# A change to a kernel

A Trainium2 kernel in raw Bass. Each change is traced through the code before it is run; then its result is given, and at the end why.

## The inputs

From the reference program:

~~~python
D_MODEL = 1024
BATCH = 1
SEQ = 2048
DEPTH = 1
D_CONV = D_MODEL
CONV_WIDTH = 3
HEAD_DIM = 64
N_HEADS = D_MODEL // HEAD_DIM
N_KV_HEADS = 2
GROUP = N_HEADS // N_KV_HEADS
D_ATTN = N_HEADS * HEAD_DIM
D_KV = N_KV_HEADS * HEAD_DIM
WINDOW = 128
BLOCK = WINDOW
ROPE_THETA = 10000.0
RMS_EPS = 1e-6
SPLITS = (D_CONV, D_CONV, D_CONV, D_CONV, D_ATTN, D_KV, D_KV, D_ATTN, D_MODEL, D_MODEL)
D_IN = int(sum(SPLITS))
SPLIT_IDX = [int(s) for s in np.cumsum(SPLITS)[:-1]]
kernel_name = "hybrid_shortconv_swa_sink_gated_merge"
_drawn_inputs = setup_inputs
def setup_inputs(seed: int = 0) -> dict:
    key = jax.random.key(seed)
    ks = jax.random.split(key, 10)
    f32 = jnp.float32
    x = jax.random.normal(ks[0], (BATCH, SEQ, D_MODEL), f32)
    g_pre = 1.0 + 0.05 * jax.random.normal(ks[1], (DEPTH, D_MODEL), f32)
    g_post = 1.0 + 0.05 * jax.random.normal(ks[2], (DEPTH, D_MODEL), f32)
    w_in = jax.random.normal(ks[3], (DEPTH, D_MODEL, D_IN), f32) * D_MODEL ** -0.5
    w_conv = jax.random.normal(ks[4], (DEPTH, CONV_WIDTH, D_CONV), f32) * CONV_WIDTH ** -0.5
    sinks = 0.5 * jax.random.normal(ks[5], (DEPTH, N_HEADS), f32)
    w_proj_conv = jax.random.normal(ks[6], (DEPTH, D_CONV, D_MODEL), f32) * D_CONV ** -0.5
    w_proj_attn = jax.random.normal(ks[7], (DEPTH, D_ATTN, D_MODEL), f32) * D_ATTN ** -0.5
    w_out = jax.random.normal(ks[8], (DEPTH, D_MODEL, D_MODEL), f32) * D_MODEL ** -0.5
    return {"x": x, "g_pre": g_pre, "g_post": g_post, "w_in": w_in, "w_conv": w_conv,
            "sinks": sinks, "w_proj_conv": w_proj_conv, "w_proj_attn": w_proj_attn, "w_out": w_out}
def setup_inputs(seed=0):
    import zlib
    import numpy as np
    out = dict(_drawn_inputs(seed))
    spreads = {}
    factors = {'sinks': 8.0}
    for name, (base, spread) in spreads.items():
        noise = np.random.default_rng([zlib.crc32(name.encode()), seed]).standard_normal(out[name].shape)
        drawn = base * np.exp(spread * noise) if base else spread * noise
        out[name] = __import__('jax').numpy.asarray(drawn.astype(out[name].dtype))
    for name, factor in factors.items():
        out[name] = (out[name] * factor).astype(out[name].dtype)
    return out
~~~

## The kernel

This version passes the check below. Parts that the changes do not touch are left out, as marked.

~~~python
from contextlib import ExitStack
import numpy as np
import concourse.bass as bass
from concourse import mybir
F32 = mybir.dt.float32
F32R = mybir.dt.float32r
ACT = mybir.ActivationFunctionType
ALU = mybir.AluOpType
P = 128
SEQ, D = 2048, 1024
KT = D // P
T = 512
NQ = SEQ // T
TT = T // P
HEADS, HD, KVH = 16, 64, 2
UNIT_HEADS = 4
GROUPS = HEADS // UNIT_HEADS
# ... lines 18 to 24 stand in the diff
def build(nc, x, wjobs, g_pre, g_post, w_conv, sinks, tables, masks, out):
    ctx = ExitStack()
    with ctx:
# ... lines 28 to 31 left out
        def sem(name):
            return ctx.enter_context(nc.semaphore(name))
# ... lines 34 to 36 left out
        m_hi = sbuf("m_hi", [P, KT, T], F32R)
        m_lo = sbuf("m_lo", [P, KT, T], F32R)
        za = sbuf("za", [P, KT, T])
        gates = sbuf("gates", [P, 2 * KT, T])
        ga, gb = gates[:, 0:KT, :], gates[:, KT:2 * KT, :]
# ... lines 42 to 49 left out
        ident = sbuf("ident", [P, P])
        gpre = sbuf("gpre", [P, D])
        taps = sbuf("taps", [P, KT, 3])
        sink = sbuf("sink", [P, HEADS])
        halo = sbuf("halo", [P, KT, 2])
# ... lines 55 to 62 left out
        mean = sbuf("mean", [P, 2 * TT])
        msq = sbuf("msq", [P, 2 * TT])
        rstd = sbuf("rstd", [P, 2 * TT])
# ... lines 66 to 71 stand in the diff
        c_u = work[:, 3 * T:4 * T + 2]
        xs = gpost = work[:, 0:D]
        v_raw = gb[:, 0, :]
        rot = [gb[:, 1 + i, :] for i in range(2)]
        qr = [gb[:, (3, 6)[i], :] for i in range(2)]
        silu_tmp = [gb[:, 4 + i, :] for i in range(2)]
# ... lines 78 to 83 stand in the diff
        s_ps = psum("s_ps", [P, UNIT_HEADS, 2 * P])
        t_ps = psum("t_ps", [P, KT, P])
        o_ps = psum("o_ps", [P, UNIT_HEADS, P])
        v_ps = psum("v_ps", [P, TT, KVH, HD])
# ... lines 88 to 93 stand in the diff
        w_loaded = [sem(f"w_loaded{i}") for i in range(2)]
        w_hi_ready = sem("w_hi_ready")
# ... lines 96 to 102 stand in the diff
        x_rstd = sem("x_rstd")
        x_normed = sem("x_normed")
        h_transposed = sem("h_transposed")
# ... lines 106 to 109 left out
        rot_ready = sem("rot_ready")
        rot_scaled = sem("rot_scaled")
        roped = sem("roped")
        rope_hi = sem("rope_hi")
        rope_lo = sem("rope_lo")
# ... lines 115 to 117 left out
        gate_sig = sem("gate_sig")
# ... lines 119 to 135 left out
        halo_in = sem("halo_in")
        tap_done = sem("tap_done")
        z_sig = sem("z_sig")
        ua_mixed = sem("ua_mixed")
        ua_hi_ready = sem("ua_hi_ready")
        ua_ready = sem("ua_ready")
# ... lines 142 to 145 left out
        tail_loaded = sem("tail_loaded")
        y_transposed = sem("y_transposed")
        y_mean = sem("y_mean")
        y_msq = sem("y_msq")
        y_rstd = sem("y_rstd")
# ... lines 151 to 177 stand in the diff
            sp.dma_start(sink[:, :], sinks.broadcast_to([P, HEADS])).then_inc(consts_loaded, 16)
            def load_pair(q, pair, nxt):
                for k in range(2):
                    sp.wait_ge(w_lo_ready, done(q, pair, k))
                    sp.dma_start(w_raw[:, k, :], wjobs[2 * nxt + k]).then_inc(w_loaded[k], 16)
            def loads(q, first, end):
                with sp.Fori(first, end) as pair:
                    load_pair(q, pair, pair + 1)
            def load_rope(q):
# ... lines 187 to 192 stand in the diff
                    with sp.Fori(0, TT) as t:
                        load_pair(q, YA + 2 * t, YA + 2 * t + 1)
                        sp.wait_ge(ua_ready, KT * (q + 1))
                        sp.wait_ge(h_transposed, TT * (q + 1) + t)
                        sp.dma_start(xs, x[bass.ds((q + 1) * T + t * P, P), :]).then_inc(xs_loaded, 16)
                        load_pair(q, YA + 2 * t + 1, YA + 2 * t + 2)
                    load_pair(q, Y, Y + 1)
                sp.wait_ge(m_ready, KT * (q + 1))
                if not last:
                    sp.wait_ge(h_transposed, TT * (q + 2))
                sp.dma_start(x_last, x[bass.ds(q * T, T), :].rearrange("(t p) d -> p t d", p=P)).then_inc(tail_loaded, 16)
# ... lines 204 to 211 stand in the diff
                quarter(q, False)
# ... lines 213 to 222 stand in the diff
                        pe.wait_ge(w_lo_ready, done(q, pair, k) - 1 + kt // (KT // 2))
                    if kt == KT - 1 and tiles is not None:
                        pe.wait_ge(tiles, per_quarter * (q + 1))
                    for n, (w, moving) in enumerate(((w_lo[k], hi), (w_hi[k], lo), (w_hi[k], hi))):
                        ins = nc.tensor.matmul(gemm[k][:, :], w[:, kt, :], moving[:, kt, :],
                                               start=kt == 0 and n == 0, stop=kt == KT - 1 and n == 2)
                    if kt % (KT // 2) == KT // 2 - 1:
                        ins.then_inc(half_job, 1)
            def jobs(q, first, end, *operand):
                with pe.Fori(first, end) as pair:
                    for k in range(2):
                        job(q, pair, k, *operand)
            h, m = (h_hi, h_lo), (m_hi, m_lo)
            ub = (qu[:, 0:HEADS:2, :], qu[:, 1:HEADS:2, :])
            def transpose_h(ready, src, dst, read=0):
                pe.wait_ge(x_normed, ready)
                if read:
                    pe.wait_ge(h_ready, read)
                for c in range(KT):
                    ins = nc.tensor.transpose(dst[:, c, :], src[:, c * P:(c + 1) * P], ident[:, :])
# ... lines 243 to 249 stand in the diff
                    for part in (1, 0):
                        ins = nc.tensor.matmul(s_ps[:, head, :], qu[:, UNIT_HEADS * g + head, b * P:(b + 1) * P],
                                               kk[:, g // 2, part, b * P:(b + 2) * P], start=part == 1, stop=part == 0)
                ins.then_inc(scores_ready, 1)
            def transpose_p(q, u):
                pe.wait_ge(probs_ready, unit(q, u))
                for part in range(2):
                    for head in range(UNIT_HEADS):
                        ins = nc.tensor.transpose(t_ps[:, UNIT_HEADS * part + head, :],
                                                  prob[u % 2][:, head, part * P:(part + 1) * P], ident[:, :])
                ins.then_inc(pt_ready, 1)
            def values(q, u):
# ... lines 262 to 267 left out
                for n in range(4):
                    part, pt = n // 2, (pt_lo, pt_hi)[n % 2][u % 2]
# ... lines 270 to 295 stand in the diff
                    else:
                        with pe.Fori(0, TT // 2) as i:
                            job(q, first + 2 * i, 0, *operand)
                            job(q, first + 2 * i, 1, *operand)
                            job(q, first + 2 * i + 1, 0, *operand)
# ... lines 301 to 319 stand in the diff
        @block.scalar
        def _(act):
            def copy(dst, src):
                return nc.scalar.activation(dst, src, ACT.Copy)
            def rotate(q, pair, k):
                act.wait_ge(half_job, done(q, pair, k))
                for a in range(4):
                    b = a ^ 1
                    ins = copy(rot[k][32 * b:32 * b + 32, :], gemm[k][32 * a:32 * a + 32, :])
                ins.then_inc(rot_ready, 1)
            def q_hi(q, n, k, head):
                act.wait_ge(roped, q * ROPED + n + 1)
                copy(qu[0:HD, head, :], qr[k][0:HD, :])
                copy(qu[HD:P, head + 1, :], qr[k][HD:P, :]).then_inc(rope_hi, 1)
            def exps(q, u, k):
                act.wait_ge(negmax_ready, unit(q, u))
                for head in range(UNIT_HEADS):
                    nc.scalar.activation(prob[k][:, head, :], prob[k][:, head, :], ACT.Exp,
                                         bias=negmax[:, k, head:head + 1], accum_out=rowsum[:, k, head:head + 1])
                nc.scalar.activation(sinkd[:, k, :], sinkd[:, k, :], ACT.Exp).then_inc(exp_done, 1)
            def split_p(q, u, k):
                act.wait_ge(pt_ready, unit(q, u))
                copy(pt_hi[k], t_flat.rearrange("p (a n) -> p a n", a=2)).then_inc(pt_hi_ready, 1)
            def move_o(q, u):
                act.wait_ge(o_ready, unit(q, u))
                copy(otmp[0:HD, :, :], o_ps[HD:P, 0:UNIT_HEADS:2, :])
                copy(otmp[HD:P, :, :], o_ps[0:HD, 1:UNIT_HEADS:2, :]).then_inc(o_moved, 1)
            def ub_hi(q, u, b, g):
                act.wait_ge(ub_gated, unit(q, u))
                copy(qu[:, UNIT_HEADS * g:UNIT_HEADS * (g + 1):2, bass.ds(b * P, P)], att[:, :, :])\
                    .then_inc(ub_hi_ready, 1)
            def merge_sigmoid(row):
                nc.scalar.activation(gates[:, row, :], gates[:, row, :], ACT.Sigmoid).then_inc(merge_sig, 1)
            def yb_hi(q, tile):
                act.wait_ge(merged, q * KT + tile + 1)
                act.wait_ge(half_job, done(q, YB, 0))
                copy(m_hi[:, tile, :], gb[:, tile, :]).then_inc(m_hi_ready, 1)
            def input_squares(n):
                act.wait_ge(xs_loaded, 16 * (n - TT + 1))
                act.wait_ge(h_ready, n)
                nc.scalar.activation(t_flat, xs, ACT.Square, scale=D ** -0.5, accum_out=mean[:, 0:1]).then_inc(x_mean, 1)
# ... lines 361 to 367 stand in the diff
                for g in range(KVH):
                    for half in range(2):
                        ins = copy(kk[HD * half:HD * (half + 1), g, 0, P:P + T], qr[0][HD * g:HD * (g + 1), :])
# ... lines 371 to 419 stand in the diff
                            merge_sigmoid(row + tile)
                            if evac:
                                yb_hi(q, tile)
                    else:
                        with act.Fori(0, TT // 2) as i:
                            n = TT * (q + 1) + (first - YA) // 2 + i
                            for k in range(4):
# ... lines 427 to 431 left out
                                if k == 2:
                                    input_hi(n, (first - YA) // 2 + i, t_ps[:, :, :])
                with act.Fori(0, KT // 2) as i:
# ... lines 435 to 454 stand in the diff
        @block.vector
        def _(dve):
            def mult(dst, a, b):
                return nc.vector.tensor_tensor(dst, a, b, ALU.mult)
            def minus(dst, a, b):
                return nc.vector.tensor_tensor(dst, a, b, ALU.subtract)
            def split_weights(loads, k):
                dve.wait_ge(w_loaded[k], 16 * loads)
                for half in range(2):
                    lo, hi = half * KT // 2, (half + 1) * KT // 2
# ... lines 465 to 467 left out
            def next_weights(q, pair, k):
                dve.wait_ge(half_job, done(q, pair, k))
                split_weights(freed(q, pair) + 1, k)
            def add_rope(q, pair, k, n):
                dve.wait_ge(rot_ready, q * ROPED + n + 1)
                mult(qr[k], gemm[k][:, :], rope[:, 0, :]).then_inc(bank_free[k], 1)
            def finish_rope(q, pair, k, n):
                dve.wait_ge(rot_scaled, q * ROPED + n + 1)
                dve.wait_ge(bank_free[k], freed(q, pair))
                nc.vector.tensor_add(qr[k], qr[k], rot[k]).then_inc(roped, 1)
            def q_lo(q, n, k, head):
                dve.wait_ge(rope_hi, q * ROPED + n + 1)
                minus(qu[HD:P, head, :], qr[k][0:HD, :], f32(qu[0:HD, head, :]))
                minus(qu[0:HD, head + 1, :], qr[k][HD:P, :], f32(qu[HD:P, head + 1, :])).then_inc(rope_lo, 1)
# ... lines 482 to 497 left out
            def denominators(q, u, k):
                dve.wait_ge(exp_done, unit(q, u))
                nc.vector.tensor_add(denom[:, k, :], rowsum[:, k, :], sinkd[:, k, :]).then_inc(denom_ready, 1)
                dve.wait_ge(denom_ready, unit(q, u))
                nc.vector.reciprocal(rden[:, k, :], denom[:, k, :]).then_inc(rden_ready, 1)
            def split_p(q, u, k):
                dve.wait_ge(pt_hi_ready, unit(q, u))
                minus(pt_lo[k], t_flat.rearrange("p (a n) -> p a n", a=2), f32(pt_hi[k])).then_inc(pt_lo_ready, 1)
# ... lines 506 to 514 left out
            def ub_lo(q, u, b, g):
                dve.wait_ge(ub_hi_ready, unit(q, u))
                row, cols = UNIT_HEADS * g, bass.ds(b * P, P)
                minus(qu[:, row + 1:row + UNIT_HEADS:2, cols], att[:, :, :], f32(qu[:, row:row + UNIT_HEADS:2, cols]))\
                    .then_inc(ub_ready, 1)
# ... lines 520 to 523 left out
            def input_lo(n, t, src):
                dve.wait_ge(h_hi_ready, n + 1)
                minus(h_lo[:, :, bass.ds(t * P, P)], src, f32(h_hi[:, :, bass.ds(t * P, P)])).then_inc(h_ready, 1)
            def merge_a(q, pair, k, tile):
                next_weights(q, pair, k)
                dve.wait_ge(merge_sig, 2 * KT * q + tile + 1)
                mult(ga[:, tile, :], gemm[k][:, :], ga[:, tile, :]).then_inc(bank_free[k], 1)
            def merge_b(q, pair, k, tile):
                next_weights(q, pair, k)
                dve.wait_ge(merge_sig, 2 * KT * q + KT + tile + 1)
                mult(gb[:, tile, :], gemm[k][:, :], gb[:, tile, :]).then_inc(bank_free[k], 1)
                dve.wait_ge(bank_free[k], freed(q, pair))
# ... lines 536 to 542 stand in the diff
                dve.wait_ge(rope_loaded, 16 * (q + 1))
                add_rope(q, KV, 0, 0)
                finish_rope(q, KV, 0, 0)
                next_weights(q, KV, 1)
                dve.wait_ge(rope_hi, q * ROPED + 1)
                for g in range(KVH):
                    own = slice(HD * g, HD * (g + 1))
                    for half in range(2):
# ... lines 551 to 631 stand in the diff
                            for k in range(2):
                                merge(q, first + i, k, 2 * i + k)
# ... lines 634 to 642 left out
                if last:
                    with dve.Fori(Y, PAIRS - 1) as pair:
                        for k in range(2):
                            next_weights(q, pair, k)
                else:
# ... lines 648 to 671 stand in the diff
        @block.gpsimd
        def _(pool):
            def split_weights(before, k):
                for half in range(2):
                    lo, hi = half * KT // 2, (half + 1) * KT // 2
                    pool.wait_ge(w_hi_ready, before + half + 1)
                    nc.gpsimd.tensor_tensor(w_lo[k][:, lo:hi, :],
                                            w_raw[:, k, lo * P:hi * P].rearrange("p (c n) -> p c n", n=P),
                                            f32(w_hi[k][:, lo:hi, :]), ALU.subtract).then_inc(w_lo_ready, 1)
            def next_weights(q, pair, k):
                split_weights(done(q, pair, k) + 2, k)
            def next_pairs(q, first, end):
                with pool.Fori(first, end) as pair:
                    for k in range(2):
                        next_weights(q, pair, k)
            def scale_rot(q, n, k):
                pool.wait_ge(rot_ready, q * ROPED + n + 1)
                nc.gpsimd.tensor_tensor(rot[k], rot[k], rope[:, 1, :], ALU.mult).then_inc(rot_scaled, 1)
            def normalise(q, u, k):
                pool.wait_ge(rden_ready, unit(q, u))
                nc.gpsimd.tensor_tensor(prob[k], prob[k],
                                        rden[:, k, :].unsqueeze(2).broadcast_to([P, UNIT_HEADS, 2 * P]),
                                        ALU.mult).then_inc(probs_ready, 1)
            def inverse_root(column, n, mean_sem, msq_sem, rstd_sem):
                cols = slice(column, column + 1)
                pool.wait_ge(mean_sem, n + 1)
# ... lines 698 to 726 stand in the diff
                    with pool.Fori(0, TT) as t:
                        next_weights(q, YA + 2 * t, 0)
                        inverse_root(0, TT * (q + 1) + t, x_mean, x_msq, x_rstd)
                        next_weights(q, YA + 2 * t, 1)
# ... lines 731 to 736 stand in the diff
            nc.gpsimd.memset(root_consts[:, 1:2], EPS).then_inc(root_consts_set, 1)
            pool.wait_ge(root_consts_set, 1)
            for t in range(TT):
# ... lines 740 to 745 stand in the diff
def weight_tiles(w_in, w_proj_conv, w_proj_attn, w_out):
# ... lines 747 to 753 stand in the diff
    w = np.concatenate(cols, axis=1)
    return np.ascontiguousarray(w.reshape(KT, P, JOBS, P).transpose(2, 1, 0, 3).reshape(JOBS, P, D))
# ... lines 756 to 785 left out
~~~

## The check

Each version is built for the chip and then run in the instruction-level simulator with its race detector on. The run must end, and the outputs must be finite and agree with the reference within bounds. A version can fail by a data race, a semaphore race, a deadlock, NaN or inf, wrong values, a read of memory that it has not written, or a refusal by the build. The simulator fills memory that was never written with NaN and refuses most reads of bytes that still belong to an earlier tile.

## Change 1, to the kernel above

~~~diff
--- before.py
+++ after.py
@@ -18,7 +18,7 @@
 UNITS = TT * GROUPS
 EPS = 1e-6
 MASKED = -1e30
-KV, ZA, Q, GATES, CONV, YA, YB, Y, PAIRS = 0, 1, 5, 9, 17, 33, 37, 41, 45
+KV, Q, ZA, GATES, CONV, YA, YB, Y, PAIRS = 0, 1, 5, 9, 17, 33, 37, 41, 45
 JOBS = 2 * PAIRS
 LEAD = 2
 ROPED = 1 + HEADS // 2
@@ -66,6 +66,8 @@
         root_consts = sbuf("root_consts", [P, 2])
         carrier = sbuf("carrier", [P, 1])
         work = sbuf("work", [P, 4 * T + 2])
+        def f32(ap):
+            return ap.bitcast(F32)
         prob = [work[:, i * 2 * T:(i + 1) * 2 * T].rearrange("p (h k) -> p h k", h=UNIT_HEADS)
                 for i in range(2)]
         c_in, c_y, c_gate = (work[:, i * T:(i + 1) * T] for i in range(3))
@@ -78,6 +80,8 @@
         def token_rows(tensor):
             return tensor.rearrange("p (t a) n -> p t (a n)", t=TT)
         x_first, x_last, y_out = token_rows(za[:, :, :]), token_rows(ga), token_rows(gb)
+        y_squares = m_lo[:, 0:2, :].rearrange("p a n -> p (a n)")
+        y_scaled_row = work[:, D:2 * D]
         pt_hi = [m_hi[:, 2 * i:2 * i + 2, :] for i in range(2)]
         pt_lo = [m_lo[:, 2 * i:2 * i + 2, :] for i in range(2)]
         gemm = [psum(f"gemm{i}", [P, T]) for i in range(2)]
@@ -88,6 +92,7 @@
         s_flat = s_ps[:, :, :].rearrange("p h k -> p (h k)")
         t_flat = t_ps[:, :, :].rearrange("p h k -> p (h k)")
         s_tiles = s_flat.rearrange("p (t k) -> p t k", k=P)
+        gain_loaded = sem("gain_loaded")
         consts_loaded = sem("consts_loaded")
         kv_zeroed = sem("kv_zeroed")
         root_consts_set = sem("root_consts_set")
@@ -96,7 +101,7 @@
         w_lo_ready = sem("w_lo_ready")
         half_job = sem("half_job")
         bank_free = [sem(f"bank_free{i}") for i in range(2)]
-        x_first_loaded = sem("x_first_loaded")
+        x_first_loaded = [sem(f"x_first_loaded{t}") for t in range(TT)]
         xs_loaded = sem("xs_loaded")
         x_mean = sem("x_mean")
         x_msq = sem("x_msq")
@@ -151,27 +156,30 @@
         y_scaled = sem("y_scaled")
         y_summed = sem("y_summed")
         out_stored = sem("out_stored")
-        N_CONSTS = 6 * 16
-        def f32(ap):
-            return ap.bitcast(F32)
+        N_CONSTS = 4 * 16
         def done(q, pair, k):
             return q * 2 * JOBS + pair * 4 + 2 * k + 2
         def freed(q, pair):
             return q * PAIRS + pair + 1
         def unit(q, u):
             return q * UNITS + u + 1
-        def slots(i):
+        def slots():
+            return ((s, s % 2) for s in range(-LEAD, 0))
+        def steps(i):
             last = isinstance(i, int)
-            for k in range(GROUPS):
-                yield k, not (last and k + 2 >= GROUPS), not (last and k + 1 >= GROUPS)
+            for g in range(GROUPS):
+                yield (g, GATES + 2 * i + (g + LEAD) // 2, not (last and g + LEAD >= GROUPS),
+                       not (last and g + 1 >= GROUPS))
         block = ctx.enter_context(nc.Block())
         @block.sync
         def _(sp):
-            sp.dma_start(x_first, x[0:T, :].rearrange("(t p) d -> p t d", p=P)).then_inc(x_first_loaded, 16)
+            for t in range(TT):
+                sp.dma_start(x_first[:, t, :], x[t * P:(t + 1) * P, :]).then_inc(x_first_loaded[t], 16)
+                if t == 0:
+                    sp.dma_start(gpre[:, :], g_pre.broadcast_to([P, D])).then_inc(gain_loaded, 16)
+                    sp.dma_start(ident[:, :], masks[:, 0:P]).then_inc(gain_loaded, 16)
             for k in range(2):
                 sp.dma_start(w_raw[:, k, :], wjobs[k]).then_inc(w_loaded[k], 16)
-            sp.dma_start(gpre[:, :], g_pre.broadcast_to([P, D])).then_inc(consts_loaded, 16)
-            sp.dma_start(ident[:, :], masks[:, 0:P]).then_inc(consts_loaded, 16)
             sp.dma_start(band[:, :, :], masks[:, P:3 * P].rearrange("p (a k) -> p a k", a=2)).then_inc(consts_loaded, 16)
             sp.dma_start(mask[:, :, :], masks[:, 3 * P:5 * P].rearrange("p (a k) -> p a k", a=2)).then_inc(consts_loaded, 16)
             sp.dma_start(taps[:, :, :], w_conv).then_inc(consts_loaded, 16)
@@ -187,6 +195,9 @@
                 sp.dma_start(rope[:, :, :], tables[q].rearrange("p (a t) -> p a t", a=2)).then_inc(rope_loaded, 16)
             def quarter(q, last):
                 loads(q, 0, YA)
+                if not last:
+                    sp.wait_ge(roped, (q + 1) * ROPED)
+                    load_rope(q + 1)
                 if last:
                     loads(q, YA, Y + 1)
                 else:
@@ -204,8 +215,6 @@
                 sp.dma_start(gpost, g_post.broadcast_to([P, D])).then_inc(tail_loaded, 16)
                 loads(q, Y + 1, PAIRS - 1)
                 if not last:
-                    sp.wait_ge(roped, (q + 1) * ROPED)
-                    load_rope(q + 1)
                     load_pair(q, PAIRS - 1, 0)
             load_rope(0)
             with sp.Fori(0, NQ - 1) as q:
@@ -213,10 +222,10 @@
             quarter(NQ - 1, True)
         @block.tensor
         def _(pe):
-            def job(q, pair, k, hi, lo, tiles=None, per_quarter=KT):
+            def job(q, pair, k, hi, lo, tiles=None, per_quarter=KT, first=False):
                 if tiles is not None:
                     pe.wait_ge(tiles, per_quarter * (q + 1) - 1)
-                if not isinstance(pair, int) or pair > KV:
+                if not first:
                     pe.wait_ge(bank_free[k], freed(q, pair) - 1)
                 for kt in range(KT):
                     if kt % (KT // 2) == 0:
@@ -243,7 +252,8 @@
                 ins.then_inc(h_transposed, 1)
             def scores(q, u):
                 b, g = divmod(u, GROUPS)
-                pe.wait_ge(rope_lo, q * ROPED + min(2 * g + 3, ROPED) if b == 0 else (q + 1) * ROPED)
+                if u == 0:
+                    pe.wait_ge(rope_lo, (q + 1) * ROPED)
                 if u > 0:
                     pe.wait_ge(scores_used, unit(q, u) - 1)
                 for head in range(UNIT_HEADS):
@@ -270,26 +280,39 @@
                     ins = nc.tensor.matmul(o_ps[:, :, :].rearrange("p h t -> p (h t)"), vv[:, b + part, g // 2, :],
                                            pt[:, part, :], start=n == 0, stop=n == 3)
                 ins.then_inc(o_ready, 1)
-            def quarter(q, last):
+            def transpose_y(n, t, dst):
+                for c in range(KT):
+                    ins = nc.tensor.transpose(dst[:, c, :], za[:, c, t * P:(t + 1) * P], ident[:, :])
+                ins.then_inc(y_transposed, 1)
+            def head(q, before):
                 pe.wait_ge(h_ready, TT * (q + 1))
-                job(q, KV, 0, *h)
-                job(q, KV, 1, *h)
-                jobs(q, ZA, ZA + 1, *h)
+                for k in range(2):
+                    job(q, KV, k, *h, first=before is None)
+                if before is None:
+                    jobs(q, Q, ZA, *h)
+                else:
+                    for t in range(TT):
+                        job(q, Q + t, 0, *h)
+                        if t > 0:
+                            pe.wait_ge(y_scaled, before * TT + t)
+                        transpose_y(before * TT + t, t, t_ps)
+                        job(q, Q + t, 1, *h)
                 pe.wait_ge(bank_free[1], freed(q, KV))
                 for b in range(TT):
                     ins = nc.tensor.transpose(v_ps[:, b, :, :].rearrange("p g d -> p (g d)"),
                                               v_raw[:, b * P:(b + 1) * P], ident[:, :])
                 ins.then_inc(v_transposed, 1)
-                jobs(q, ZA + 1, GATES - 1, *h)
+            def quarter(q, last):
+                jobs(q, ZA, GATES, *h)
                 for s in range(-LEAD, UNITS):
-                    if s + 2 < UNITS:
-                        scores(q, s + 2)
+                    if s + LEAD < UNITS:
+                        scores(q, s + LEAD)
+                    if s >= 0:
+                        values(q, s)
                     if 0 <= s + 1 < UNITS:
                         transpose_p(q, s + 1)
-                    if s >= 0:
-                        values(q, s)
-                    job(q, GATES + s // 2, s % 2, *h)
-                jobs(q, CONV, YA, *h)
+                    job(q, GATES + (s + LEAD) // 2, s % 2, *h)
+                jobs(q, CONV + 1, YA, *h)
                 for first, operand in ((YA, (*m, ua_ready)), (YB, (*ub, ub_ready, UNITS))):
                     if last:
                         jobs(q, first, first + KT // 2, *operand)
@@ -301,19 +324,19 @@
                             transpose_h(TT * (q + 1) + (first - YA) // 2 + i + 1, xs, t_ps)
                             job(q, first + 2 * i + 1, 1, *operand)
                 jobs(q, Y, PAIRS, *m, m_ready)
+                if not last:
+                    head(q + 1, q)
+                    return
+                for k in range(2):
+                    pe.wait_ge(bank_free[k], freed(q, PAIRS - 1))
                 for t in range(TT):
-                    if t == 0:
-                        for k in range(2):
-                            pe.wait_ge(bank_free[k], freed(q, PAIRS - 1))
                     if t >= 2:
                         pe.wait_ge(y_scaled, q * TT + t - 1)
-                    for c in range(KT):
-                        ins = nc.tensor.transpose((s_tiles, t_ps)[t % 2][:, c, :], za[:, c, t * P:(t + 1) * P],
-                                                  ident[:, :])
-                    ins.then_inc(y_transposed, 1)
-            pe.wait_ge(consts_loaded, N_CONSTS)
+                    transpose_y(q * TT + t, t, (s_tiles, t_ps)[t % 2])
+            pe.wait_ge(gain_loaded, 2 * 16)
             for t in range(TT):
                 transpose_h(t + 1, x_first[:, t, :], (t_ps, s_tiles)[t % 2], max(t - 1, 0))
+            head(0, None)
             with pe.Fori(0, NQ - 1) as q:
                 quarter(q, False)
             quarter(NQ - 1, True)
@@ -361,7 +384,14 @@
             def input_hi(n, t, src):
                 act.wait_ge(h_transposed, n + 1)
                 copy(h_hi[:, :, bass.ds(t * P, P)], src).then_inc(h_hi_ready, 1)
-            def quarter(q, last):
+            def squares_y(n, src, dst, column):
+                act.wait_ge(y_transposed, n + 1)
+                nc.scalar.activation(dst, src, ACT.Square, scale=D ** -0.5,
+                                     accum_out=mean[:, column:column + 1]).then_inc(y_mean, 1)
+            def store_y(n, row):
+                act.wait_ge(y_summed, n + 1)
+                act.dma_start(out[bass.ds(n * P, P), :], row).then_inc(out_stored, 16)
+            def head(q, before):
                 rotate(q, KV, 0)
                 act.wait_ge(roped, q * ROPED + 1)
                 act.wait_ge(kv_carried, q + 1)
@@ -371,49 +401,59 @@
                 ins.then_inc(rope_hi, 1)
                 act.wait_ge(half_job, done(q, KV, 1))
                 copy(v_raw, gemm[1][:, :]).then_inc(bank_free[1], 1)
-                def attention_gate(pair, k):
-                    act.wait_ge(half_job, done(q, pair, k))
-                    nc.scalar.activation(silu_tmp[k], gemm[k][:, :], ACT.Sigmoid).then_inc(gate_sig, 1)
-                for k in range(2):
-                    attention_gate(ZA, k)
+                with act.Fori(0, TT) as i:
+                    rotate(q, Q + i, 0)
+                    if before is not None:
+                        squares_y(before * TT + i, t_flat, y_squares, TT)
+                    q_hi(q, 1 + 2 * i, 0, 4 * i)
+                    rotate(q, Q + i, 1)
+                    q_hi(q, 2 + 2 * i, 1, 4 * i + 2)
+                    if before is not None:
+                        store_y(before * TT + i, x_last[:, i, :])
                 act.wait_ge(v_transposed, q + 1)
                 copy(vv[:, 1:1 + TT, :, 0:HD], v_ps[:, :, :, :]).then_inc(v_hi_ready, 1)
-                with act.Fori(ZA + 1, Q) as pair:
+            def conv_c(q, c):
+                act.wait_ge(half_job, done(q, CONV + 2 * c, 0))
+                copy(c_in, gemm[0][:, :]).then_inc(bank_free[0], 1)
+            def conv_gate(q, c):
+                act.wait_ge(half_job, done(q, CONV + 2 * c + 1, 1))
+                nc.scalar.activation(c_gate, gemm[1][:, :], ACT.Sigmoid).then_inc(z_sig, 1)
+                act.wait_ge(ua_mixed, q * KT + c + 1)
+                copy(m_hi[:, c, :], c_y).then_inc(ua_hi_ready, 1)
+            def quarter(q, last):
+                with act.Fori(ZA, GATES) as pair:
                     for k in range(2):
-                        attention_gate(pair, k)
-                with act.Fori(0, 3) as i:
-                    for k in range(2):
-                        rotate(q, Q + i, k)
-                    for k in range(2):
-                        q_hi(q, 1 + 2 * i + k, k, 4 * i + 2 * k)
-                for k in range(2):
-                    exps(q, k, k)
-                    if k == 1:
+                        act.wait_ge(half_job, done(q, pair, k))
+                        nc.scalar.activation(silu_tmp[k], gemm[k][:, :], ACT.Sigmoid).then_inc(gate_sig, 1)
+                def copy_gate(row, pair, k):
+                    act.wait_ge(half_job, done(q, pair, k))
+                    copy(gates[:, row, :], gemm[k][:, :]).then_inc(bank_free[k], 1)
+                for s, k in slots():
+                    if s == -1:
                         split_p(q, 0, 0)
-                    rotate(q, GATES - 1, k)
-                    q_hi(q, 7 + k, k, 12 + 2 * k)
+                    exps(q, s + LEAD, k)
+                    copy_gate(s + LEAD, GATES, k)
                 def attention_step(i):
-                    for k, more_scores, more_transposes in slots(i):
-                        u = GROUPS * i + k
+                    for g, pair, more_scores, more_transposes in steps(i):
+                        u, k = GROUPS * i + g, g % 2
+                        move_o(q, u)
                         if more_transposes:
-                            split_p(q, u + 1, (k + 1) % 2)
+                            split_p(q, u + 1, 1 - k)
                         if more_scores:
-                            exps(q, u + 2, k % 2)
-                        move_o(q, u)
-                        ub_hi(q, u, i, k)
-                        act.wait_ge(half_job, done(q, GATES + 2 * i + k // 2, k % 2))
-                        copy(gates[:, u, :], gemm[k % 2][:, :]).then_inc(bank_free[k % 2], 1)
+                            exps(q, u + LEAD, k)
+                        ub_hi(q, u, i, g)
+                        if more_scores:
+                            copy_gate(u + LEAD, pair, k)
+                        elif k == 0:
+                            conv_c(q, 0)
                 with act.Fori(0, TT - 1) as i:
                     attention_step(i)
                 attention_step(TT - 1)
-                with act.Fori(0, KT) as c:
-                    act.wait_ge(half_job, done(q, CONV + 2 * c, 0))
+                conv_gate(q, 0)
+                with act.Fori(1, KT) as c:
                     act.wait_ge(bank_free[1], freed(q, CONV + 2 * c - 1))
-                    copy(c_in, gemm[0][:, :]).then_inc(bank_free[0], 1)
-                    act.wait_ge(half_job, done(q, CONV + 2 * c + 1, 1))
-                    nc.scalar.activation(c_gate, gemm[1][:, :], ACT.Sigmoid).then_inc(z_sig, 1)
-                    act.wait_ge(ua_mixed, q * KT + c + 1)
-                    copy(m_hi[:, c, :], c_y).then_inc(ua_hi_ready, 1)
+                    conv_c(q, c)
+                    conv_gate(q, c)
                 for first, row, evac in ((YA, 0, False), (YB, KT, True)):
                     if last:
                         with act.Fori(0, KT) as tile:
@@ -435,20 +475,21 @@
                     for k in range(2):
                         act.wait_ge(half_job, done(q, Y + i, k))
                         copy(za[:, 2 * i + k, :], gemm[k][:, :]).then_inc(bank_free[k], 1)
-                for t in range(TT):
-                    act.wait_ge(y_transposed, q * TT + t + 1)
-                    nc.scalar.activation(y_out[:, t, :], (s_flat, t_flat)[t % 2], ACT.Square, scale=D ** -0.5,
-                                         accum_out=mean[:, TT + t:TT + t + 1]).then_inc(y_mean, 1)
-                for t in range(TT):
-                    act.wait_ge(y_summed, q * TT + t + 1)
-                    act.dma_start(out[bass.ds(q * T + t * P, P), :], y_out[:, t, :]).then_inc(out_stored, 16)
+                if not last:
+                    head(q + 1, q)
+                else:
+                    for t in range(TT):
+                        squares_y(q * TT + t, (s_flat, t_flat)[t % 2], y_out[:, t, :], TT + t)
+                    for t in range(TT):
+                        store_y(q * TT + t, y_out[:, t, :])
                 act.wait_ge(out_stored, (q + 1) * TT * 16)
-            act.wait_ge(x_first_loaded, 16)
             for t in range(TT):
+                act.wait_ge(x_first_loaded[t], 16)
                 nc.scalar.activation(y_out[:, t, :], x_first[:, t, :], ACT.Square, scale=D ** -0.5,
                                      accum_out=mean[:, t:t + 1]).then_inc(x_mean, 1)
             for t in range(TT):
                 input_hi(t, t, (t_ps, s_tiles)[t % 2][:, :, :])
+            head(0, None)
             with act.Fori(0, NQ - 1) as q:
                 quarter(q, False)
             quarter(NQ - 1, True)
@@ -536,7 +577,13 @@
                 nc.vector.tensor_add(gb[:, tile, :], gb[:, tile, :], ga[:, tile, :]).then_inc(merged, 1)
                 dve.wait_ge(m_hi_ready, q * KT + tile + 1)
                 minus(m_lo[:, tile, :], gb[:, tile, :], f32(m_hi[:, tile, :])).then_inc(m_ready, 1)
-            def quarter(q, last):
+            def finish_y(n, t, src, column, scaled, total):
+                dve.wait_ge(y_rstd, n + 1)
+                nc.vector.scalar_tensor_tensor(scaled, src, rstd[:, column:column + 1], gpost, ALU.mult, ALU.mult)\
+                    .then_inc(y_scaled, 1)
+                dve.wait_ge(y_scaled, n + 1)
+                nc.vector.tensor_add(total, scaled, x_last[:, t, :]).then_inc(y_summed, 1)
+            def head(q, before):
                 nc.vector.tensor_copy(kk[:, :, :, 0:P], f32(kk[:, :, :, T:T + P]))
                 nc.vector.tensor_copy(vv[:, 0, :, :], f32(vv[:, TT, :, :])).then_inc(kv_carried, 1)
                 next_weights(q, KV, 0)
@@ -551,81 +598,84 @@
                         ins = minus(kk[HD * half:HD * (half + 1), g, 1, P:P + T], qr[0][own, :],
                                     f32(kk[own, g, 0, P:P + T]))
                 ins.then_inc(rope_lo, 1)
-                def attention_gate(pair, k, n):
-                    next_weights(q, pair, k)
-                    dve.wait_ge(gate_sig, q * KT + n + 1)
-                    mult(za[:, n, :], gemm[k][:, :], silu_tmp[k]).then_inc(bank_free[k], 1)
-                for k in range(2):
-                    attention_gate(ZA, k, k)
+                with dve.Fori(0, TT) as i:
+                    next_weights(q, Q + i, 0)
+                    add_rope(q, Q + i, 0, 1 + 2 * i)
+                    finish_rope(q, Q + i, 0, 1 + 2 * i)
+                    if before is not None:
+                        dve.wait_ge(tail_loaded, 32 * (before + 1))
+                        finish_y(before * TT + i, i, t_flat, TT, y_scaled_row, x_last[:, i, :])
+                    q_lo(q, 1 + 2 * i, 0, 4 * i)
+                    next_weights(q, Q + i, 1)
+                    add_rope(q, Q + i, 1, 2 + 2 * i)
+                    finish_rope(q, Q + i, 1, 2 + 2 * i)
+                    q_lo(q, 2 + 2 * i, 1, 4 * i + 2)
                 dve.wait_ge(v_hi_ready, q + 1)
                 minus(vv[:, 1:1 + TT, :, HD:2 * HD], v_ps[:, :, :, :], f32(vv[:, 1:1 + TT, :, 0:HD]))\
                     .then_inc(v_ready, 1)
-                with dve.Fori(1, KT // 2) as i:
+            def conv_taps(q, c):
+                pair, tap = CONV + 2 * c, 3 * (q * KT + c)
+                nc.vector.tensor_copy(c_u[:, 0:2], halo[:, c, :]).then_inc(halo_in, 1)
+                dve.wait_ge(bank_free[0], freed(q, pair))
+                mult(c_u[:, 2:T + 2], gemm[1][:, :], c_in).then_inc(bank_free[1], 1)
+                dve.wait_ge(halo_in, q * KT + c + 1)
+                dve.wait_ge(bank_free[1], freed(q, pair))
+                nc.vector.tensor_scalar(c_y, c_u[:, 0:T], taps[:, c, 0:1], None, ALU.mult).then_inc(tap_done, 1)
+                nc.vector.tensor_copy(halo[:, c, :], c_u[:, T:T + 2])
+                dve.wait_ge(tap_done, tap + 1)
+                nc.vector.scalar_tensor_tensor(c_y, c_u[:, 1:T + 1], taps[:, c, 1:2], c_y, ALU.mult, ALU.add)\
+                    .then_inc(tap_done, 1)
+                dve.wait_ge(tap_done, tap + 2)
+                nc.vector.scalar_tensor_tensor(c_y, c_u[:, 2:T + 2], taps[:, c, 2:3], c_y, ALU.mult, ALU.add)\
+                    .then_inc(tap_done, 1)
+            def conv_gate(q, c):
+                pair = CONV + 2 * c + 1
+                next_weights(q, pair, 0)
+                dve.wait_ge(tap_done, 3 * (q * KT + c) + 3)
+                mult(c_y, gemm[0][:, :], c_y).then_inc(bank_free[0], 1)
+                next_weights(q, pair, 1)
+                dve.wait_ge(z_sig, q * KT + c + 1)
+                mult(c_gate, gemm[1][:, :], c_gate).then_inc(bank_free[1], 1)
+                dve.wait_ge(bank_free[1], freed(q, pair))
+                mult(c_y, c_y, c_gate).then_inc(ua_mixed, 1)
+                dve.wait_ge(ua_hi_ready, q * KT + c + 1)
+                minus(m_lo[:, c, :], c_y, f32(m_hi[:, c, :])).then_inc(ua_ready, 1)
+            def quarter(q, last):
+                with dve.Fori(0, KT // 2) as i:
                     for k in range(2):
-                        attention_gate(ZA + i, k, 2 * i + k)
-                with dve.Fori(0, 3) as i:
-                    next_weights(q, Q + i, 0)
-                    add_rope(q, Q + i, 0, 1 + 2 * i)
-                    finish_rope(q, Q + i, 0, 1 + 2 * i)
-                    next_weights(q, Q + i, 1)
-                    add_rope(q, Q + i, 1, 2 + 2 * i)
-                    q_lo(q, 1 + 2 * i, 0, 4 * i)
-                    finish_rope(q, Q + i, 1, 2 + 2 * i)
-                    q_lo(q, 2 + 2 * i, 1, 4 * i + 2)
-                for k in range(2):
-                    scale_scores(q, k, k, k)
-                    if k == 1:
+                        next_weights(q, ZA + i, k)
+                        dve.wait_ge(gate_sig, q * KT + 2 * i + k + 1)
+                        mult(za[:, 2 * i + k, :], gemm[k][:, :], silu_tmp[k]).then_inc(bank_free[k], 1)
+                for s, k in slots():
+                    scale_scores(q, s + LEAD, k, s + LEAD)
+                    if s == -1:
                         split_p(q, 0, 0)
-                    denominators(q, k, k)
-                    next_weights(q, GATES - 1, k)
-                    add_rope(q, GATES - 1, k, 7 + k)
-                    finish_rope(q, GATES - 1, k, 7 + k)
-                    q_lo(q, 7 + k, k, 12 + 2 * k)
+                    denominators(q, s + LEAD, k)
+                    next_weights(q, GATES, k)
                 def attention_step(i):
-                    for k, more_scores, more_transposes in slots(i):
-                        u = GROUPS * i + k
+                    for g, pair, more_scores, more_transposes in steps(i):
+                        u, k = GROUPS * i + g, g % 2
                         if more_scores:
-                            scale_scores(q, u + 2, k % 2, (k + 2) % GROUPS)
-                            if k == 1:
+                            scale_scores(q, u + LEAD, k, (g + LEAD) % GROUPS)
+                            if g + LEAD == GROUPS - 1:
                                 nc.vector.tensor_copy(mask[:, 0, :], band[:, 0, :]).then_inc(mask_full, 1)
+                        gate_o(q, u, i, g)
                         if more_transposes:
-                            split_p(q, u + 1, (k + 1) % 2)
-                        gate_o(q, u, i, k)
+                            split_p(q, u + 1, 1 - k)
                         if more_scores:
-                            denominators(q, u + 2, k % 2)
-                        ub_lo(q, u, i, k)
-                        next_weights(q, GATES + 2 * i + k // 2, k % 2)
+                            denominators(q, u + LEAD, k)
+                        ub_lo(q, u, i, g)
+                        next_weights(q, pair, k)
                 with dve.Fori(0, TT - 1) as i:
                     attention_step(i)
                 attention_step(TT - 1)
-                with dve.Fori(0, KT) as c:
-                    pair = CONV + 2 * c
-                    tap = 3 * (q * KT + c)
-                    next_weights(q, pair, 0)
-                    nc.vector.tensor_copy(c_u[:, 0:2], halo[:, c, :]).then_inc(halo_in, 1)
-                    next_weights(q, pair, 1)
-                    dve.wait_ge(bank_free[0], freed(q, pair))
-                    mult(c_u[:, 2:T + 2], gemm[1][:, :], c_in).then_inc(bank_free[1], 1)
-                    dve.wait_ge(halo_in, q * KT + c + 1)
-                    dve.wait_ge(bank_free[1], freed(q, pair))
-                    nc.vector.tensor_scalar(c_y, c_u[:, 0:T], taps[:, c, 0:1], None, ALU.mult).then_inc(tap_done, 1)
-                    nc.vector.tensor_copy(halo[:, c, :], c_u[:, T:T + 2])
-                    dve.wait_ge(tap_done, tap + 1)
-                    nc.vector.scalar_tensor_tensor(c_y, c_u[:, 1:T + 1], taps[:, c, 1:2], c_y, ALU.mult, ALU.add)\
-                        .then_inc(tap_done, 1)
-                    dve.wait_ge(tap_done, tap + 2)
-                    nc.vector.scalar_tensor_tensor(c_y, c_u[:, 2:T + 2], taps[:, c, 2:3], c_y, ALU.mult, ALU.add)\
-                        .then_inc(tap_done, 1)
-                    next_weights(q, pair + 1, 0)
-                    dve.wait_ge(tap_done, tap + 3)
-                    mult(c_y, gemm[0][:, :], c_y).then_inc(bank_free[0], 1)
-                    next_weights(q, pair + 1, 1)
-                    dve.wait_ge(z_sig, q * KT + c + 1)
-                    mult(c_gate, gemm[1][:, :], c_gate).then_inc(bank_free[1], 1)
-                    dve.wait_ge(bank_free[1], freed(q, pair + 1))
-                    mult(c_y, c_y, c_gate).then_inc(ua_mixed, 1)
-                    dve.wait_ge(ua_hi_ready, q * KT + c + 1)
-                    minus(m_lo[:, c, :], c_y, f32(m_hi[:, c, :])).then_inc(ua_ready, 1)
+                conv_taps(q, 0)
+                conv_gate(q, 0)
+                with dve.Fori(1, KT) as c:
+                    for k in range(2):
+                        next_weights(q, CONV + 2 * c, k)
+                    conv_taps(q, c)
+                    conv_gate(q, c)
                 for first, merge in ((YA, merge_a), (YB, merge_b)):
                     if last:
                         with dve.Fori(0, KT // 2) as i:
@@ -648,24 +698,25 @@
                     with dve.Fori(Y, PAIRS) as pair:
                         for k in range(2):
                             next_weights(q, pair, k)
+                if not last:
+                    head(q + 1, q)
+                    return
                 dve.wait_ge(tail_loaded, 32 * (q + 1))
                 for t in range(TT):
-                    dve.wait_ge(y_rstd, q * TT + t + 1)
-                    nc.vector.scalar_tensor_tensor(y_out[:, t, :], (s_flat, t_flat)[t % 2], rstd[:, TT + t:TT + t + 1],
-                                                   gpost, ALU.mult, ALU.mult).then_inc(y_scaled, 1)
-                    dve.wait_ge(y_scaled, q * TT + t + 1)
-                    nc.vector.tensor_add(y_out[:, t, :], y_out[:, t, :], x_last[:, t, :]).then_inc(y_summed, 1)
+                    finish_y(q * TT + t, t, (s_flat, t_flat)[t % 2], TT + t, y_out[:, t, :], y_out[:, t, :])
             nc.vector.memset(halo[:, :, :], 0.0)
             for k in range(2):
                 split_weights(1, k)
             nc.vector.memset(kk[:, :, :, :].bitcast(F32), 0.0)
             nc.vector.memset(vv[:, :, :, :].bitcast(F32), 0.0).then_inc(kv_zeroed, 1)
-            dve.wait_ge(consts_loaded, N_CONSTS)
+            dve.wait_ge(gain_loaded, 2 * 16)
             for t in range(TT):
                 norm_input(t, x_first[:, t, :], t)
             for t in range(TT):
                 input_lo(t, t, (t_ps, s_tiles)[t % 2][:, :, :])
             dve.wait_ge(kv_zeroed, 1)
+            dve.wait_ge(consts_loaded, N_CONSTS)
+            head(0, None)
             with dve.Fori(0, NQ - 1) as q:
                 quarter(q, False)
             quarter(NQ - 1, True)
@@ -698,29 +749,32 @@
                 nc.gpsimd.tensor_tensor(msq[:, cols], mean[:, cols], root_consts[:, 1:2], ALU.add).then_inc(msq_sem, 1)
                 pool.wait_ge(msq_sem, n + 1)
                 nc.gpsimd.tensor_tensor(rstd[:, cols], msq[:, cols], root_consts[:, 0:1], ALU.pow).then_inc(rstd_sem, 1)
-            def quarter(q, last):
+            def head(q, before):
                 next_weights(q, KV, 0)
                 pool.wait_ge(rope_loaded, 16 * (q + 1))
                 scale_rot(q, 0, 0)
                 next_weights(q, KV, 1)
-                next_pairs(q, ZA, Q)
-                with pool.Fori(0, 3) as i:
-                    for k in range(2):
-                        next_weights(q, Q + i, k)
-                        scale_rot(q, 1 + 2 * i + k, k)
-                for k in range(2):
-                    normalise(q, k, k)
-                    next_weights(q, GATES - 1, k)
-                    scale_rot(q, 7 + k, k)
+                with pool.Fori(0, TT) as i:
+                    next_weights(q, Q + i, 0)
+                    scale_rot(q, 1 + 2 * i, 0)
+                    if before is not None:
+                        inverse_root(TT, before * TT + i, y_mean, y_msq, y_rstd)
+                    next_weights(q, Q + i, 1)
+                    scale_rot(q, 2 + 2 * i, 1)
+            def quarter(q, last):
+                next_pairs(q, ZA, GATES)
+                for s, k in slots():
+                    normalise(q, s + LEAD, k)
+                    next_weights(q, GATES, k)
                 def attention_step(i):
-                    for k, more_scores, _ in slots(i):
+                    for g, pair, more_scores, _ in steps(i):
                         if more_scores:
-                            normalise(q, GROUPS * i + k + 2, k % 2)
-                        next_weights(q, GATES + 2 * i + k // 2, k % 2)
+                            normalise(q, GROUPS * i + g + LEAD, g % 2)
+                        next_weights(q, pair, g % 2)
                 with pool.Fori(0, TT - 1) as i:
                     attention_step(i)
                 attention_step(TT - 1)
-                next_pairs(q, CONV, YA)
+                next_pairs(q, CONV + 1, YA)
                 if last:
                     next_pairs(q, YA, PAIRS - 1)
                 else:
@@ -731,6 +785,8 @@
                         next_weights(q, YA + 2 * t + 1, 0)
                         next_weights(q, YA + 2 * t + 1, 1)
                     next_pairs(q, Y, PAIRS)
+                    head(q + 1, q)
+                    return
                 for t in range(TT):
                     inverse_root(TT + t, q * TT + t, y_mean, y_msq, y_rstd)
             nc.gpsimd.memset(root_consts[:, 0:1], -0.5)
@@ -740,6 +796,7 @@
                 inverse_root(t, t, x_mean, x_msq, x_rstd)
             for k in range(2):
                 split_weights(2 * k, k)
+            head(0, None)
             with pool.Fori(0, NQ - 1) as q:
                 quarter(q, False)
             quarter(NQ - 1, True)
@@ -747,7 +804,7 @@
     widths = (D, D, D, D, D, KVH * HD, KVH * HD, D, D, D)
     ends = np.cumsum(widths)
     xc, bg, cg, zc, q, k, v, za, ga, gb = (w_in[:, e - w:e] for e, w in zip(ends, widths))
-    cols = [k, v, za, q, ga, gb]
+    cols = [k, v, q, za, ga, gb]
     for c in range(KT):
         cols += [m[:, c * P:(c + 1) * P] for m in (cg, xc, bg, zc)]
     cols += [w_proj_conv, w_proj_attn, w_out]
~~~

### Trace

1. Hunks in order.
- Constants: Q=1, ZA=5 (swapped); `cols` reordered to match.
- `f32` moved up; new views `y_squares` (m_lo rows 0:2, float32r), `y_scaled_row` (work[:, 1024:2048]).
- New semaphore `gain_loaded`; `x_first_loaded` per tile; N_CONSTS 64; `slots`/`steps` rewritten.
- SP: first loads split; `load_rope(q+1)` moved earlier.
- PE: `first` flag; `scores` waits `rope_lo` only at u=0; `head(q, before)` with y transposes into t_ps; gate jobs shifted by LEAD.
- ACT, DVE, Pool: `head` holds KV, Q and the previous quarter's y tail; pair CONV (17) joins the attention loop; v transposes follow the Q jobs.

2. Constants. SP issues two `gain_loaded` DMAs (32) and four `consts_loaded` DMAs, band, mask, taps, sink (64). Both waits use the full totals. Pairs: KV 0, Q 1..4, ZA 5..8, gates 9..16, matching `[k, v, q, za, ga, gb]`. Counts agree.

3. Pair indices. PE: s=-2..15 gives pair 9+(s+2)//2 = 9,9,10,…,17,17 with k=s%2, then `jobs(q, CONV+1, YA)`. `steps`: i=0,g=0 gives pair 10, k 0 (PE s=0: 10); i=3,g=3 gives 17, k 1. `copy_gate` rows 0,1 in `slots`, rows 2..15 for u=0..13; u=14 calls `conv_c(q,0)` on bank 0; `conv_taps(q,0)` frees bank 1. Each bank gets one `bank_free` increment per pair.

4. `first`. For head(0) no wait; for head(q+1, q) the wait is freed(q+1,0)-1 = 45(q+1) = freed(q,44), the last za copy. This also orders `transpose_y`'s read of za.

5. v_raw is gb row 0; rot, qr, silu_tmp are gb rows 1..6. ACT's rotate in head(q+1) follows done(q+1,KV,0), after the Y jobs, which waited `m_ready`, so DVE's gb reads are finished. x_last is ga, disjoint from gb. The v transposes wait `bank_free[1] >= freed(q,KV)`, and the first later write to gb row 0 is `copy_gate(8,…)`, behind ACT's `v_transposed` wait. No hazard.

6. t_ps in head. Transpose t waits `y_scaled >= before*4+t`, which is DVE's read for tile t-1; that read follows y_rstd, y_mean, hence ACT's read. For t=0, earlier t_ps readers (`input_hi`, `input_lo`) are covered by `pe.wait_ge(h_ready, TT*(q+1))`. After head, `transpose_p(q,0)` waits `probs_ready`, downstream of DVE's last `finish_y`. ACT and DVE never read t_ps together.

7. Single column TT of mean/msq/rstd. ACT's `squares_y` i+1 waits y_transposed, behind y_scaled i, behind y_rstd i, behind Pool's read of mean. rstd is rewritten after y_mean i+1, so after DVE's read i. In the last quarter, columns 4..7 are used; column 4 was last read in head(3,2), far upstream.

8. `y_scaled_row` overlaps prob[1], c_gate (1024:1536) and c_u; gpost is work[0:1024]. Conv use ended before `ua_ready`. prob is next written by `scale_scores` on DVE, after the ZA loop. The row is rewritten by the next `finish_y` on DVE; between them stand waits on `rope_hi`, `bank_free` and `y_rstd`, and the earlier reader is the same engine's `tensor_add`. Whether that write-after-read is formally covered: y_rstd i+1 derives from y_scaled i, so only DVE's in-order queue separates them. A detector report is possible.

9. `y_squares`. ACT writes Square output into m_lo rows 0:2, declared F32R, the dtype ACT already writes via `copy(m_hi…)`; the Trainium skill does not say whether Square with `accum_out` may target it. Earlier readers: Y jobs. ACT's za copy waited done(q,44,1), the last matmul, and the Trainium skill (TensorE page) states matmuls complete in program order. Later writer: `split_p` on DVE into pt_lo[0], after y_rstd. Ordered.

10. Stores from x_last. `store_y` waits y_summed; ACT ends quarter q with `out_stored >= (q+1)*64`, four stores having been issued in head. ga is next written by `copy_gate` on ACT, after that wait. SP's reload of x_last waits `m_ready`. gpost reload follows the same wait. Closed.

11. qr reuse, trip i to i+1. DVE `add_rope(…,0)` rewrites qr[0] after `q_lo` waited `rope_hi` for ACT's read. For i=0, DVE waited `rope_hi >= q*9+1` before the kk subtractions. rot[k]: `rotate(q,Q+i,0)` overwrites rot[0]; ACT earlier waited `roped` for that bank in `q_hi`, or `roped >= q*9+1` for i=0. rot[1] at i=0 has no earlier use in this quarter. Counts: n runs 0..8, nine increments, ROPED=9.

12. qu in head(q+1): earlier readers were YB jobs (`ub`), complete before the Y jobs. `scores` u=0 waits `rope_lo >= 9(q+1)`, all of Q.

13. za. In the ZA loop DVE writes za after `next_weights` waits done(q,5,k), later in PE order than every `transpose_y`. For q=0, x_first aliases za; its transposes precede head(0). Fine.

14. Deadlock in head, before=0, trip 0. PE: job(1,1,0), transpose, job(1,1,1). ACT: rotate, squares, `q_hi` waiting roped. DVE: weights, add_rope, finish_rope (Pool `scale_rot`), then `tail_loaded >= 32`, issued by SP before `loads(q,Y+1,…)`. Pool: `inverse_root` then `next_weights(Q,1)`. Job (Q,1) needs w_lo from `next_weights(KV,1)`, already done, and bank 1 freed by the v_raw copy. Trip 1: job(2,0) needs the split from `next_weights(Q,0)`, done. No cycle. `load_rope(q+1)`: `roped >= 9(q+1)` is met in head(q), before `loads(q,0,YA)` ends; it covers DVE's rope reads and, through `rot_scaled`, Pool's.

15. Attention order. PE now runs scores(s+2), values(s), transpose_p(s+1), job. `transpose_p(u+1)` overwrites t_ps; the last readers are `split_p(u)` on ACT and DVE. `values(u)` precedes it, and its waits (lines 262 to 267) are left out. ACT: move_o(u), split_p(u+1), exps(u+2). DVE: scale_scores(u+2) writes prob[k], last read by `transpose_p(u)`; DVE's `split_p(u)` waited pt_hi_ready, behind pt_ready, in the previous step. pt_hi[1-k] is written after `o_ready(u)`, so values(u-1) is done. Slots: s=-2 PE scores(0); s=-1 scores(1) waits scores_used 1, then transpose_p(0); DVE scale_scores(1), split_p(0); ACT split_p(0), exps(1). No cycle. `scale_scores` and `gate_o` are left out.

16. Conv c=0. `conv_c(q,0)` writes c_in = work[0:512], inside prob[0], at u=14. prob[0] last held unit 14: transposed at s=13, and ACT's `split_p(14)` waited pt_ready. ACT's own exps preceded Pool's normalise. `conv_taps` writes c_u (prob[1], unit 15) after DVE's `split_p(15)`; c_y lies in prob[0]; c_gate is written after done(18,1). The dropped `bank_free[1]` wait guarded c_in reads of a previous c, absent here. `copy(m_hi[:,0])` and m_lo follow pair 18, after values(15). `conv_taps` reads gemm[1] after `next_weights(17,1)`.

17. mask. The condition g+2==3 equals the old k==1. Unchanged.

18. Weighing. No certain fault was found. The riskiest new access is ACT's write of `y_squares` into m_lo and the repeated t_ps overwrite, closed by `pe.wait_ge(y_scaled, before * TT + t)` and the half_job waits. Remaining doubts are the same-engine reuse in step 8 and the float32r output in step 9. The forecast is a pass.

Verdict before the run: it passes the check (chance of passing: 62 in 100).

### Result

The version failed with a data race.

~~~text
RaceCondition: Single-core race (core 0)
WRITE(gates) without proper synchronization with prior op READ(gates) which is DVE instruction #25, but this WRITE is only synchronized with DVE instructions through #21.
Prior Instruction I-5086 : DVE TensorTensor out=[dt.float32r@kk_set+164608:[[2560, 64], [1, 512]]] in=[dt.float32@gates_set+5632:[[8192, 64], [1, 512]], dt.float32@kk_set+128:[[2560, 64], [1, 512]]] op=AluOpType.subtract 
Current Instruction I-5113 : DVE TensorTensor wait:S[rot_ready]>=R[DVE_tmp_5110] out=[dt.float32@gates_set+5632:[[8192, 128], [1, 512]]] in=[dt.float32@gemm0_set:[[512, 128], [1, 512]], dt.float32@rope_set:[[1024, 128], [1, 512]]] op=AluOpType.mult  update:S[bank_free0]++1
~~~

## Trying a fix

The message pairs a DVE `subtract` reading `gates` at 5632 with a later DVE `mult` writing it. 5632 is 11 × 512, row 11: `qr[0]`. The reader writes `kk` part 1; the writer is the Q loop's first `add_rope`. Its `rot_ready` and `half_job` waits trace back to the KV job's `roped` and `bank_free[0]`, which precede the `subtract`s. Step 11's `rope_hi` covers only ACT's read. The change put Q straight after KV; previously ZA jobs carried later DVE `bank_free` increments into that chain. DVE must wait for `rope_lo`, already incremented by the last `subtract`. Waiting once before the loop suffices: in later trips, each `finish_rope` waits for a `bank_free` increment following the other bank's `q_lo`; this also covers step 8's `tensor_add`.

~~~diff
--- before.py
+++ after.py
@@ -599,4 +599,5 @@
                                     f32(kk[own, g, 0, P:P + T]))
                 ins.then_inc(rope_lo, 1)
+                dve.wait_ge(rope_lo, q * ROPED + 1)
                 with dve.Fori(0, TT) as i:
                     next_weights(q, Q + i, 0)
~~~

Nine `rope_lo` increments fall in each head, so `q * ROPED + 1` is met exactly by the last KV `subtract`, and all four reads of `qr[0]` precede the write. DVE makes every increment itself, the next one after this wait, so neither a deadlock nor a semaphore race follows. The run stopped in a head, so later faults could be hidden: the `y_squares` output, or the reordered attention and its left-out waits. The printed chains there look closed. Chance of passing: 76 in 100.

The patched version passed the check.

The patched version passed, so the added wait met the detector, and no fault hidden behind it surfaced; it was not run on a chip. The patch cures the fault that the check reports: the first `add_rope` of the Q loop now waits by semaphore for all four subtractions, which stood before it in DVE's queue already. The Q-before-ZA order and the rest of the change stay, and the printed lines show no other place to mend.

## Why change 1 failed

The message shows the check's rule: a compute write must be ordered by semaphores, directly or through other engines, or by an explicit drain, behind an earlier read of the same bytes, even when one engine does both.

In the earlier kernel the `attention_gate` jobs stood between. Their DVE `bank_free` increments reached the Q jobs on PE and returned to DVE through `half_job`.

The Trainium skill calls the VectorE queue strict FIFO (PSUM page), and what it measures as stale on one engine is read-after-write (VectorE page). Harm on a chip is therefore unlikely, though no version was run on one.

The trace in hindsight. Step 11 went wrong: "For i=0, DVE waited `rope_hi >= q*9+1` before the kk subtractions." That sentence is true, but it covers only ACT's read. The subtractions themselves read `qr[0][own, :]` after that wait, and the step never listed DVE as a reader. The printed code shows `ins.then_inc(rope_lo, 1)` with no DVE wait on `rope_lo` before `add_rope`. Step 1 noted the Q/ZA swap, but no step listed the ordering that left with it.

Step 11's reason for later trips is also incomplete: `q_lo` reads `qr[k]` on DVE, and the wait on `rope_hi` comes before that read.

Step 5's "No hazard" holds for `v_raw`, `x_last` and the earlier quarter's readers of gb, but not for `qr[0]`, which lies among the rows it lists. Step 8 is false in saying that only the queue separates the uses of `y_scaled_row`: the second `finish_rope` of each trip waits for a `bank_free[1]` increment that DVE makes after the `tensor_add`. Step 18's forecast of a pass failed, and neither doubt that it lists is the fault reported. The patched version keeps those lines, and the float32r output doubted in step 9, unchanged.

To carry over. When a change removes a block from between a buffer's last read and its next write, list every reader, those on the writing engine included. For each, name the wait before the write that reaches, directly or through other engines, an increment on that read's own instruction or, for a compute read, on a later compute instruction or explicit drain of the reader's engine; or, for a compute read by the writing engine itself, an explicit drain between the two.
